# A change to a kernel

A Trainium2 kernel in raw Bass. Each change is traced through the code before it is run; then its result is given, and at the end why.

## The inputs

From the reference program:

~~~python
D_MODEL = 1024
BATCH = 1
SEQ = 512
DEPTH = 2
EXPAND = 2
D_INNER = EXPAND * D_MODEL
N_MEM = 256
EPS = 1e-6
NEG = -1e30
BIG = 1e30
POOL_WINDOWS = (2, 4, 8, 16)
POOL_WIDTH = 3 * D_INNER // 8
POOL_GROUP = POOL_WIDTH // len(POOL_WINDOWS)
RET_HEADS = 4
RET_DK = 128
RET_DV = 192
RET_CHUNK = 128
ROPE_BASE = 10000.0
MEM_HEADS = 4
MEM_DH = 128
MEM_WIDTH = MEM_HEADS * MEM_DH
NSA_HEADS = 12
NSA_KV = 2
NSA_HPG = NSA_HEADS // NSA_KV
NSA_DH = 128
CMP_BLOCK = 32
CMP_STRIDE = 16
CMP_HIDDEN = 256
SLC_BLOCK = 64
SLC_TOPK = 8
WINDOW = 512
NSA_QBLOCK = 32
REL_BUCKETS = 32
REL_MAX_DIST = 128
EVEN_SPLITS = (POOL_WIDTH, RET_HEADS * RET_DK, RET_HEADS * RET_DK, RET_HEADS * RET_DV, MEM_WIDTH, D_INNER)
ODD_SPLITS = (NSA_HEADS * NSA_DH,) + (NSA_KV * NSA_DH,) * 6 + (3 * NSA_HEADS, MEM_WIDTH, D_INNER)
EVEN_COLS = sum(EVEN_SPLITS)
ODD_COLS = sum(ODD_SPLITS)
DEPTH_2 = 1
FOURIER_WIDTH = D_MODEL // 2
FOURIER_GROUPS = 4
SSM_WIDTH = D_MODEL // 2
SSM_GROUP_CH = 16
def setup_inputs(seed=0):
    out = dict(first_inputs(seed))
    for name, value in second_inputs(seed + 1).items():
        if name != "x":
            out[name + "_2"] = value
    return out
def setup_inputs(seed=0):
    import zlib
    import numpy as np
    out = dict(_drawn_inputs(seed))
    spreads = {}
    factors = {'mem_norm_g': 5.456,
     'od_cmp_pe': 2.803,
     'od_cmp_b1': 46.024,
     'mix_norm_g_2': 2.912,
     'ssm_A_re_2': 64.0,
     'router_group_b_2': 15.666,
     'router_expert_b_2': 20.141,
     'final_norm_g_2': 8.107,
     'ssm_B_re_2': 2.764,
     'ssm_B_im_2': 2.688,
     'ssm_C_re_2': 2.878,
     'ssm_C_im_2': 2.97,
     'ffn_norm_g_2': 4.013}
    for name, (base, spread) in spreads.items():
        noise = np.random.default_rng([zlib.crc32(name.encode()), seed]).standard_normal(out[name].shape)
        drawn = base * np.exp(spread * noise) if base else spread * noise
        out[name] = __import__('jax').numpy.asarray(drawn.astype(out[name].dtype))
    for name, factor in factors.items():
        out[name] = (out[name] * factor).astype(out[name].dtype)
    return out
~~~

## The kernel

This version passes the check below. Parts that the changes do not touch are left out, as marked.

~~~python
from contextlib import ExitStack, contextmanager
import numpy as np
import concourse.bass as bass
from concourse import mybir
ALU = mybir.AluOpType
ACT = mybir.ActivationFunctionType
AX_X = mybir.AxisListType.X
F32 = mybir.dt.float32
F32R = mybir.dt.float32r
I32 = mybir.dt.int32
U32 = mybir.dt.uint32
P = 128
S = 512
NT = S // P
D = 1024
KD = D // P
EPS = 1e-6
BIG = 1e30
POOL_W, N_WIN = 768, 4
WINDOWS = (2, 4, 8, 16)
PG = POOL_W // N_WIN
PH = PG // 2
RH, RDK, RDV = 4, 128, 192
MH, MDH, N_MEM = 4, 128, 256
# ... lines 25 to 27 left out
NH, NKV, DH = 12, 2, 128
# ... lines 29 to 34 left out
GP = SG // 2
# ... lines 36 to 38 left out
DE = 512
KE = DE // P
SLOTS = 64
# ... lines 42 to 44 left out
SLOT = 4096
RING, NRING = 0, 3
# ... lines 47 to 49 left out
U0 = Y0 + 8192
Z0 = U0 + 8192
# ... lines 52 to 55 left out
def shape_constants():
# ... lines 57 to 70 left out
    band = []
# ... lines 72 to 102 left out
def view(k, off, *shape):
    n = int(np.prod(shape))
    ap = [t[:, off - lo:off - lo + n] for lo, hi, t in k.mem if lo <= off and off + n <= hi][0]
    if len(shape) == 2:
        return ap.rearrange("p (a b) -> p a b", a=shape[0])
    if len(shape) == 3:
        return ap.rearrange("p (a b c) -> p a b c", a=shape[0], b=shape[1])
    if len(shape) == 4:
        return ap.rearrange("p (a b c d) -> p a b c d", a=shape[0], b=shape[1], c=shape[2])
    return ap
def rounded(k, name, off, a, b):
    home = k.nc.alloc_sbuf_tensor_at(name, [P, a * b], F32R, offset=k.base + 4 * off).ap()
# ... lines 115 to 126 left out
        self.sem, self.n = sem, 0
    def inc(self, ins, by=1):
# ... lines 129 to 156 left out
        self.ps = ctx.enter_context(nc.psum_tensor("ps", [P, 8, 512], F32))
# ... lines 158 to 167 left out
        self.misc = C0 + 256
    def lasting_sem(self, name):
        return self.ctx.enter_context(self.nc.semaphore(name))
    def sem(self, name):
        s = self.nc.alloc_semaphore(name)
        self.phase_sems.append(s)
        return s
# ... lines 175 to 190 left out
    def link(self, eng, ins, which=None):
        c = which or self.dve_step
        c.inc(ins)
        eng.wait_ge(c.sem, c.n)
    def slot(self, n):
        return RING + ((n + (n >= 4)) % NRING) * SLOT
def weight_chunks(k):
    d = k.d
    w = []
    def cols(phase, src, lo, n):
# ... lines 201 to 227 left out
        use = PHASES.index(k.chunks[n][0])
# ... lines 229 to 243 left out
        self.i, self.n, self.what, self.col, self.width, self.turned, self.t = i, n, what, col, width, turned, t
        self.last, self.done, self.evac, self.place = last, done, evac, place
        self.bank = i % 8
# ... lines 247 to 249 left out
    for c, (what, lo, n, turned) in enumerate(table):
# ... lines 251 to 293 left out
        self.what, self.col, self.width, self.turned, self.t = what, col, width, turned, t
        self.evac, self.place, self.bank = evac, place, 4 * (block % 2) + t
class SplitProjection:
    def __init__(self, k, name, table, src, on_act=(), after=None):
        self.k, self.after = k, after
# ... lines 299 to 303 left out
        for n, (what, lo, w, turned) in enumerate(self.table):
# ... lines 305 to 312 left out
        self.loaded = [k.sem(f"{name}_piece_loaded{i}") for i in range(2)]
# ... lines 314 to 325 left out
    def sync(self, sp, begun=0):
# ... lines 327 to 332 left out
    def scalar_split(self, act, n):
        if n < len(self.table):
            act.wait_ge(self.loaded[n % 2], 16 * (n // 2 + 1))
            if n >= 2:
                act.wait_ge(self.group_done, self.upto[n - 2])
            elif self.after:
                act.wait_ge(self.after.group_done, self.after.upto[n - 2])
            act.copy(self.part(n, 0), self.raw(n)).then_inc(self.high, 1)
    def vector_split(self, dve, n):
        if n < len(self.table):
            dve.wait_ge(self.high, n + 1)
            dve.tensor_tensor(self.part(n, 1), self.raw(n), self.part(n, 0).bitcast(F32),
                              ALU.subtract).then_inc(self.low, 1)
# ... lines 346 to 378 left out
class Norm:
# ... lines 380 to 384 left out
        self.sd = k.stat[:, stat + 2 * T:stat + 3 * T]
        self.rs = k.stat[:, stat + 3 * T:stat + 4 * T]
        self.squared, self.mean, self.root = k.sem(name + "_squared"), k.sem(name + "_mean"), k.sem(name + "_root")
        self.normed, self.turned, self.ready = k.sem(name + "_normed"), k.sem(name + "_turned"), k.sem(name + "_uT")
        self.low = k.sem(name + "_low_ready")
        self.prior = prior
    def scalar_sums(self, act, loaded=None):
        for m in range(self.T):
# ... lines 393 to 396 left out
            ins = act.activation(self.scratch, self.src[:, m, :], ACT.Square, accum_out=self.ss[:, m:m + 1])
# ... lines 398 to 410 left out
    def tensor_turn(self, pe, normed=None):
        if normed is None:
            pe.wait_ge(self.normed, self.T)
        for kk in range(KD):
# ... lines 415 to 424 left out
    def scalar_high(self, act):
        for kk in range(KD):
            act.wait_ge(self.turned, kk + 1)
            act.activation(self.k.u_parts[:, 0, kk, :], self.k.ps[:, kk, :], ACT.Copy,
                           scale=self.gT[:, kk:kk + 1]).then_inc(self.ready, 1)
    def vector_low(self, dve):
        for kk in range(KD):
# ... lines 432 to 435 left out
    def scalar_out(self, act):
        for kk in range(KD):
            act.wait_ge(self.turned, (kk | 1) + 1)
            act.activation(self.uT[:, kk, :], self.turned_to(kk), ACT.Copy,
                           scale=self.gT[:, kk:kk + 1]).then_inc(self.ready, 1)
# ... lines 441 to 445 left out
        self.normed = [view(k, Y0 + 2048 * i + 1024, D) for i in range(2)]
        self.gains = [view(k, Y0 + 2048 * (2 + i) + 1024, D) for i in range(len(gains))]
        self.ss, self.sd, self.rs = ([k.stat[:, 12 * i + 4 * j:12 * i + 4 * j + 4] for i in range(2)] for j in range(3))
# ... lines 449 to 600 left out
def mem_in(k):
# ... lines 602 to 607 left out
    k.mv = [view(k, Z0 + 10240, MT, 512), view(k, Z0 + 12288, MT, 512)]
    const_loaded, ident_loaded, gain_loaded = (k.sem(n) for n in ("const_loaded", "ident_loaded", "gain_loaded"))
    pp = Prep(k)
    table, hot, tab = view(k, Y0 + 2048, NH), view(k, Y0 + 2064, 2048), view(k, Y0 + 4112, 2048)
# ... lines 612 to 618 left out
    with k.block() as block:
# ... lines 620 to 715 left out
        def _(dve):
# ... lines 717 to 725 left out
            def take_read_out():
                for i in range(4):
                    dve.wait_ge(pp.c_T, i + 1)
                    by_half = k.ps[:, (7, 0, 1, 2)[i], :].rearrange("p (q a c) -> p q a c", a=2, c=SC)
                    for a in range(2):
                        half = slice(SN * a, SN * (a + 1))
                        ins = dve.tensor_scalar(pp.CT[half, i // 2, GP * (i % 2):GP * (i % 2 + 1), :], by_half[half, :, a, :],
# ... lines 733 to 812 left out
def even_in(k):
    nc, d = k.nc, k.d
    x_nat = view(k, H0, NT, D)
    za = view(k, H0, NT, POOL_W)
    rq, rk = view(k, Z0, NT, 512), view(k, Z0 + 2048, NT, 512)
    rv = view(k, Z0 + 4096, NT, RH * RDV)
# ... lines 819 to 832 left out
    with k.block() as block:
# ... lines 834 to 868 left out
        def _(act):
            turn.scalar_high(act)
            pr.scalar_split(act, 0)
            for g in pr.groups:
                if g.t == 0:
                    pr.scalar_split(act, g.n + 1)
                if g.t == 0 and g.part and 1 <= g.block <= 4:
                    s, bank = g.block - 1, 4 * ((g.block + 1) % 2)
                    for i in range(4):
# ... lines 878 to 880 left out
                        act.copy(W1[i // 2][:, i % 2, :], k.ps[:, bank + i, :]).then_inc(w_out, 1)
# ... lines 882 to 891 left out
        def _(dve):
# ... lines 893 to 895 left out
            for g in pr.groups:
# ... lines 897 to 902 left out
                if g.what in ("rq", "rk"):
                    dve.wait_ge(pr.emptied["dve"], g.place - 1)
                    tab = 0 if g.what == "rq" else 2
# ... lines 906 to 915 left out
                    ins = dve.tensor_tensor(o[:, :, 64:128], o[:, :, 64:128], tmp, ALU.add)
                elif g.what == "xq":
                    ins = dve.tensor_scalar(k.xqT[:, g.col // P + g.t, :], bank, -(MDH ** -0.5), None, ALU.mult)
                else:
                    dst = za if g.what == "za" else rv
                    ins = dve.tensor_copy(dst[:, g.t, g.col:g.col + g.width], bank)
                ins.then_inc(pr.emptied["dve"], 1)
class MemAttention:
    def __init__(self, k, name, layer, xqT, scratch, stat):
        self.k, self.mk, self.mv, self.xqT = k, k.mk[layer], k.mv[layer], xqT
# ... lines 926 to 929 left out
        self.scored, self.low, self.exped, self.turned, self.copied, self.mixed, self.stored = (
            k.sem(f"{name}_{n}") for n in ("scored", "low", "exped", "turned", "copied", "mixed", "stored"))
        self.steps = [(h, t) for h in range(MH) for t in range(NT)]
    def tensor(self, pe, guest=None):
        k, n = self.k, len(self.steps)
        for u in range(n + 3):
            if guest:
                guest(u)
            if u < n:
# ... lines 939 to 941 left out
                pe.matmul(k.ps[:, u % 2, 0:N_MEM], self.xqT[:, h, t * P:(t + 1) * P], self.mk[:, h, :],
                          start=True, stop=True).then_inc(self.scored, 1)
            if 2 <= u < n + 2:
                v = u - 2
                pe.wait_ge(self.exped, v + 1)
                if v >= 2:
                    pe.wait_ge(self.copied, v - 1)
# ... lines 949 to 952 left out
            if u >= 3:
                v = u - 3
                h = self.steps[v][0]
                pe.wait_ge(self.copied, v + 1)
                if v >= 2:
                    pe.wait_ge(self.stored, v - 1)
# ... lines 959 to 961 left out
                mm.then_inc(self.mixed, 1)
    def scalar(self, act, guest=None):
        for u in range(len(self.steps) + 3):
# ... lines 965 to 971 left out
            if u >= 4:
                act.wait_ge(self.stored, u - 3)
            act.activation(self.p[:, u % 3, :], self.k.ps[:, u % 2, 0:N_MEM], ACT.Exp, scale=-1.0,
                           bias=self.st[:, u % 4, 0:1], accum_out=self.st[:, u % 4, 1:2]).then_inc(self.exped, 1)
    def vector(self, dve, guest=None):
        k, n = self.k, len(self.steps)
        for u in range(n + 3):
            if guest:
                guest(u)
            if u < n:
                dve.wait_ge(self.scored, u + 1)
# ... lines 983 to 985 left out
            if 2 <= u < n + 2:
                v = u - 2
                dve.wait_ge(self.turned, v + 1)
                if v >= 2:
                    dve.wait_ge(self.mixed, v - 1)
                dve.tensor_copy(self.pT[:, v % 2, :, :], k.ps[:, 2 + v % 2, 0:N_MEM]
                                .rearrange("p (m q) -> p m q", m=MT)).then_inc(self.copied, 1)
            if u >= 3:
                v = u - 3
                h, t = self.steps[v]
                dve.wait_ge(self.mixed, v + 1)
                k.link(dve, dve.reciprocal(self.st[:, v % 4, 2:3], self.st[:, v % 4, 1:2]))
                ys = self.y[:, t, 1536 + h * MDH:1536 + (h + 1) * MDH]
                dve.scalar_tensor_tensor(out=ys, in0=k.ps[:, 4 + v % 2, 0:MDH], scalar=self.st[:, v % 4, 2:3],
                                         in1=ys, op0=ALU.mult, op1=ALU.mult).then_inc(self.stored, 1)
def even_mix(k):
    nc, d = k.nc, k.d
    za = view(k, H0, NT, POOL_W)
    rq, rk = view(k, Z0, NT, 512), view(k, Z0 + 2048, NT, 512)
    rv = view(k, Z0 + 4096, NT, RH * RDV)
    rqT, rkT = view(k, U0, RH, S), view(k, U0 + 2048, RH, S)
    decay = view(k, U0 + 4096, RH, S)
    att = view(k, Z0, 2, NT, S)
    pooled = [view(k, U0 + 7168, 2, S), view(k, H0 + 3072, 2, S)]
# ... lines 1010 to 1034 stand in the diff
        @block.tensor
        def _(pe):
            for i in range(2 * RH):
                src = rq if i % 2 == 0 else rk
# ... lines 1039 to 1155 stand in the diff
    PA, PD = view(k, PREP, 2, 2 * GP, L + 1), view(k, PREP + 576, 2, 2 * GP, L + 1)
    CT = view(k, PREP + 1152, 2, 2 * GP, SC)
    tmpV = view(k, PREP + 2176, GP // 4, L + 1, SC)
    V = view(k, V0, 2 * 2, GP, (L + 1) * SC)
    pool.dma_start(view(k, PREP, 1152), k.keep_dram[:, 0:1152]).then_inc(loaded, 16)
    pool.dma_start(view(k, PREP + 1152, 1024), k.ct_dram).then_inc(loaded, 16)
    pool.wait_ge(loaded, 32)
    for dr in range(2):
        pw = (PA, PD)[dr]
        for q4 in range(4):
            q = slice(GP * dr + 4 * q4, GP * dr + 4 * q4 + 4)
# ... lines 1167 to 1175 left out
            k.link(pool, pool.tensor_tensor(o_im, o_im, tmpV, ALU.subtract), step)
def out_projection(k, name, h_dram, spill, gains, loaded_ahead, split_ahead, table=False):
# ... lines 1178 to 1181 left out
    turned, high, low, loaded, added, spilled = (
        k.sem(f"{name}_{n}") for n in ("turned", "y_high", "y_low", "h_loaded", "added", "spilled"))
# ... lines 1184 to 1193 left out
    with k.block() as block:
# ... lines 1195 to 1200 left out
        def _(pool):
            pool.dma_start(h, h_dram.rearrange("(m p) n -> p m n", p=P)).then_inc(loaded, 16)
# ... lines 1203 to 1234 left out
        def _(act):
            for n in range(KI // HALF):
                if n >= split_ahead:
                    pr.scalar_split(act, n)
                for kk in range(HALF * n, HALF * (n + 1)):
                    act.wait_ge(turned, kk + 1)
                    act.copy(parts[kk // KD][:, 0, kk % KD, :], k.ps[:, turned_bank(kk), :]).then_inc(high, 1)
# ... lines 1242 to 1248 left out
        def _(dve):
            for n in range(KI // HALF):
                if n >= split_ahead:
                    pr.vector_split(dve, n)
                for kk in range(HALF * n, HALF * (n + 1)):
                    dve.wait_ge(high, kk + 1)
                    dve.tensor_tensor(parts[kk // KD][:, 1, kk % KD, :], k.ps[:, turned_bank(kk), :],
                                      parts[kk // KD][:, 0, kk % KD, :].bitcast(F32), ALU.subtract).then_inc(low, 1)
            dve.wait_ge(loaded, 16)
            dve.memset(tail.eps, EPS).then_inc(tail.eps_set, 1)
# ... lines 1259 to 1268 left out
def odd_in(k):
# ... lines 1270 to 1295 left out
    with k.block() as block:
# ... lines 1297 to 1367 left out
        def _(act):
            for g in pr.groups:
# ... lines 1370 to 1386 left out
                if g.what == "vwgl":
                    act.copy(k.vw[:, g.t, :], bank[:, 0:256])
                    ins = act.activation(k.gsig[:, g.t, :], bank[:, 256:292], ACT.Sigmoid)
                else:
                    ins = act.activation(y[:, g.t, g.col:g.col + g.width], bank, ACT.Silu)
                ins.then_inc(pr.emptied["act"], 1)
        @block.vector
        def _(dve):
            for g in pr.groups:
# ... lines 1396 to 1402 left out
                if g.t == 0 and g.part and FIRST <= g.block < TURN:
                    r, bank = g.block - FIRST, 4 * ((g.block + 1) % 2)
                    dve.wait_ge(sum_mm, r + 1)
                    for kv in range(2):
                        s = k.ps[tokens[kv], bank, 0:CMP_HID]
                        if r:
                            dve.wait_ge(sum_out, r)
                            ins = dve.tensor_tensor(raw[tokens[kv]], raw[tokens[kv]], s, ALU.add)
                        else:
                            ins = dve.tensor_copy(raw[tokens[kv]], s)
# ... lines 1413 to 1427 left out
                if g.what == "q":
                    ins = dve.tensor_scalar(k.qT[:, g.col // P + g.t, :], bank, -(DH ** -0.5), None, ALU.mult)
                elif g.what == "xq":
                    ins = dve.tensor_scalar(k.xqT[:, g.col // P + g.t, :], bank, -(MDH ** -0.5), None, ALU.mult)
                elif g.what == "kcvc":
                    for half in range(2):
                        dst = k.kc2[:, g.t // NKV, half, g.t % NKV, :].rearrange("p (j l) -> p j l", l=16)
                        ins = dve.tensor_tensor(dst, bank.rearrange("p (j l) -> p j l", l=16),
                                                spread(k.posT[:, g.t // NKV, half, :], 1, S // 16), ALU.add)
                elif g.turned:
                    ins = dve.tensor_copy({"ks": k.ksT, "kw": k.kwT}[g.what][:, g.t, :], bank)
                else:
                    ins = dve.tensor_copy(k.vs[:, g.t, :], bank)
                ins.then_inc(pr.emptied["dve"], 1)
def nsa(k):
# ... lines 1443 to 1465 left out
    scored, low, exped, turned, cop_a, cop_v, mixed, stored = (
# ... lines 1467 to 1477 left out
    with k.block() as block:
# ... lines 1479 to 1618 left out
        def _(dve):
# ... lines 1620 to 1630 left out
            def scale(t):
# ... lines 1632 to 1646 left out
            for u in range(n + 3):
# ... lines 1648 to 1666 left out
                if u >= 3:
# ... lines 1668 to 1677 left out
                    ys = y[:, t, h * DH:(h + 1) * DH]
# ... lines 1679 to 1952 left out
class SplitOut:
# ... lines 1954 to 1959 left out
    def scalar(self, act, n):
        wait_chunk(self.k, act, self.first + n)
        for j in range(4):
            at = slice(2 * j, 2 * j + 2)
            act.copy(self.parts[n][0][:, at, :], self.raw[n][:, at, :]).then_inc(self.high[n], 1)
    def vector(self, dve, n, j):
        at = slice(2 * j, 2 * j + 2)
        dve.wait_ge(self.high[n], j + 1)
        dve.tensor_tensor(self.parts[n][1][:, at, :], self.raw[n][:, at, :], self.parts[n][0][:, at, :].bitcast(F32),
                          ALU.subtract).then_inc(self.low[n], 1)
def mix_mid(k):
    nc, d = k.nc, k.d
    ys, gyT = view(k, H0, NT, 512), view(k, H0 + 2048, 4, S)
# ... lines 1973 to 1992 left out
    with k.block() as block:
        @block.sync
        def _(sp):
            sp.dma_start(ys, k.ys_dram.rearrange("(m p) n -> p m n", p=P)).then_inc(ys_in, 16)
# ... lines 1997 to 2048 left out
        def _(act):
            act.wait_ge(k.four_joined, 1)
            act.copy(ft[0], k.FT).then_inc(ft_high, 1)
            k.last_sums(act)
            wait_chunk(k, act, first)
            for kk in range(4):
                act.copy(w4[0][:, kk, :], raw[0][:, kk, :]).then_inc(w4_high, 1)
            wait_chunk(k, act, first + 1)
            act.copy(w5[0], raw[1]).then_inc(w5_high, 1)
# ... lines 2058 to 2060 left out
            for c in range(4):
                act.wait_ge(gy_ok, c + 1)
                act.copy(gy[0][:, c, :], gyT[:, c, :]).then_inc(gy_high, 1)
            wait_chunk(k, act, first + 2)
            for kk in range(4):
                act.copy(w6[0][:, kk, :], raw[2][:, kk, :]).then_inc(w6_high, 1)
            for c in range(4):
# ... lines 2068 to 2070 left out
                act.copy(sg[0][:, c, :], sgT[:, c, :]).then_inc(sg_high, 1)
            k.split_out.scalar(act, 0)
        @block.vector
        def _(dve):
# ... lines 2075 to 2089 left out
            dve.tensor_tensor(w5[1], raw[1], w5[0].bitcast(F32), ALU.subtract).then_inc(w5_low, 1)
# ... lines 2091 to 2111 left out
            for b, (m, n) in enumerate(blocks):
# ... lines 2113 to 2121 left out
                dve.tensor_tensor(dst, dst, tmp[:, b % 2, :], ALU.add).then_inc(p_ok, 1)
                if b % 2:
                    k.split_out.vector(dve, 0, b // 2)
            dve.wait_ge(p_ok, 8)
HOMES = (Y0, Y0 + SLOT, N0, U0, U0 + SLOT, RING + 2 * SLOT, RING, RING + SLOT, H0)
N_HOMES = len(HOMES)
def expert_source(k, e, i):
# ... lines 2129 to 2135 stand in the diff
    return EPG * (FOUR * half + s) + j
def part_at(i, r):
    return 6 * (i // 2) + (2 * (i % 2) + r if r < 2 else 4 + i % 2)
def expert_view(k, n):
    shape = (KD, DE) if n % 6 < 4 else (2, 2, D)
# ... lines 2141 to 2147 stand in the diff
def on_pool(n):
    return n >= N_HOMES and (n - N_HOMES) % 6 >= 4
def part_sem(k, n):
    if on_pool(n):
        at = n - N_HOMES
        return k.late_loaded[2 * (at // 6 % 2) + at % 6 - 4], sum(on_pool(i) for i in range(n % 12, n + 1, 12))
    return k.part_loaded[n % N_HOMES], sum(not on_pool(i) for i in range(n % N_HOMES, n + 1, N_HOMES))
def wait_expert_part(k, eng, n):
    sem, count = part_sem(k, n)
    eng.wait_ge(sem, 16 * count)
def mix_out(k):
# ... lines 2159 to 2161 left out
    hT = [view(k, o, KD, P) for o in (Z0 + 9216, k.misc)]
# ... lines 2163 to 2177 left out
    before = view(k, R0 + 744, P)
# ... lines 2179 to 2188 left out
    ss, sd, rs, eps = (k.stat[:, 4 * i:4 * i + 4] for i in range(4))
    first = first_chunk(k, "mix_out")
    k.x3_stored = k.lasting_sem("x3_stored")
    k.part_loaded = [k.lasting_sem(f"expert_part_loaded{i}") for i in range(N_HOMES)]
# ... lines 2193 to 2203 left out
    with k.block() as block:
        @block.sync
        def _(sp):
            sp.dma_start(h, k.h_dram[1].rearrange("(m p) n -> p m n", p=P)).then_inc(h_in, 16)
            sp.dma_start(gain, d["ffn_norm_g_2"].to_broadcast([P, D])).then_inc(small, 16)
# ... lines 2209 to 2212 left out
            sp.dma_start(br[:, 0:EG], d["router_group_b_2"].to_broadcast([P, EG])).then_inc(small, 16)
            sp.dma_start(br[:, EG:], d["router_expert_b_2"].to_broadcast([P, NE])).then_inc(small, 16)
# ... lines 2215 to 2327 left out
        def _(act):
            for kk in range(KD):
                act.wait_ge(m_T, kk + 1)
                act.copy(mT_high[:, kk, :], k.ps[:, kk, :]).then_inc(m_a, 1)
# ... lines 2332 to 2353 left out
        def _(dve):
# ... lines 2355 to 2368 left out
            def norm(m):
                dve.wait_ge(rooted, m + 1)
                k.link(dve, dve.reciprocal(rs[:, m:m + 1], sd[:, m:m + 1]))
                dve.scalar_tensor_tensor(out=hn[:, m, :, :].rearrange("p k c -> p c k"),
                                         in0=h[:, m, :].rearrange("p (c k) -> p c k", k=KD), scalar=rs[:, m:m + 1],
                                         in1=gain.rearrange("p (c k) -> p c k", k=KD), op0=ALU.mult, op1=ALU.mult
                                         ).then_inc(gained, 1)
            def low(m):
                dve.wait_ge(hn_high, m + 1)
                dve.tensor_tensor(k.hn_parts[:, 1, m, :, :], hn[:, m, :, :],
                                  k.hn_parts[:, 0, m, :, :].bitcast(F32), ALU.subtract).then_inc(hn_low, 1)
# ... lines 2380 to 2409 left out
            dve.memset(eps, EPS).then_inc(eps_set, 1)
# ... lines 2411 to 2445 left out
            dve.tensor_tensor(eg, lg[:, :, 0:EG], spread(tops[:, :, 0], 2, EG), ALU.subtract).then_inc(ge_ok, 1)
            dve.tensor_tensor(sm[:, 3, :], tops_e[:, :, 1], tops_e[:, :, 0], ALU.subtract).then_inc(ex_in, 1)
            dve.wait_ge(ge_out, 1)
            k.link(dve, dve.tensor_reduce(sm[:, 4, :], eg, AX_X, ALU.add))
class Route:
# ... lines 2451 to 2466 left out
    def weights(self, dve):
# ... lines 2468 to 2492 left out
STORES = 2
def moe(k):
    nc, ps = k.nc, k.ps
# ... lines 2496 to 2507 left out
    stored = [k.sem(f"moe_stored{i}") for i in range(STORES)]
# ... lines 2509 to 2511 left out
    with k.block() as block:
# ... lines 2513 to 2522 left out
        def _(pool):
            for e in range(n_pairs):
# ... lines 2525 to 2532 left out
                pool.indirect_dma_start(k.y_dram, bass.IndirectOffsetOnAxis(ap=k.slot_row[:, e:e + 1].bitcast(U32), axis=0),
                                        yn[:, e % STORES, :], None, bounds_check=2 * S - 1, oob_is_err=False
                                        ).then_inc(stored[e % STORES], 16)
            last.gpsimd(pool)
        @block.tensor
        def _(pe):
# ... lines 2539 to 2557 left out
                    for m in range(NT):
                        mm = pe.matmul(ps[:, PLACE, 2 * i:2 * i + 2], picks[:, q % 2, m, P * i:P * (i + 1)],
                                       k.slot_table[:, :, m, expert_at(FOUR * q)], start=m == 0, stop=m == NT - 1)
                mm.then_inc(place_mm, 1)
            def hidden(e, bank, w, done):
                x = xT[:, e // FOUR % 2, :, SLOTS * (e % FOUR):SLOTS * (e % FOUR + 1)]
                for kk in range(KD):
# ... lines 2565 to 2572 stand in the diff
                    mm = pe.matmul(ps[:, ROWS, 0:NE], k.ones, k.M[:, m, :], start=m == 0, stop=m == NT - 1)
                mm.then_inc(k.count_done, 1)
            def result(pair):
                if pair == 0:
                    pe.wait_ge(count_out, 1)
                pe.wait_ge(aT_ready, 2 * pair + 2)
                if pair:
# ... lines 2580 to 2583 left out
                for c in range(2):
                    for h in range(2):
                        for j in range(2):
                            for i in range(2):
                                mm = pe.matmul(ps[SLOTS * i:SLOTS * (i + 1), ROWS + c, :],
                                               aT[:, i, j, SLOTS * h:SLOTS * (h + 1)], w[i][:, h, j, 512 * c:512 * (c + 1)],
# ... lines 2590 to 2619 left out
        def _(act):
            def rows(pair):
                act.wait_ge(y_done, pair + 1)
                if pair >= STORES:
                    act.wait_ge(stored[pair % STORES], 16 * (pair // STORES))
                for c in range(2):
                    act.copy(yn[:, pair % STORES, 512 * c:512 * (c + 1)], ps[:, ROWS + c, :]).then_inc(rows_ready, 1)
# ... lines 2627 to 2688 left out
class MoreBlocks:
    def __init__(self, k, y_done, rows_ready, stored):
# ... lines 2691 to 2706 left out
        self.homes = [view(k, RING + SLOT * i, *((KD, DE) if i < 2 else (KE, D))) for i in range(3)]
        (self.listed, self.loaded, self.picked, self.x_done, self.x_ready, self.gu_done, self.silu_done, self.a_ready,
         self.y_done, self.y_ready, self.turned, self.rows_ready, self.stored, self.placed) = (
            k.sem("more_" + n) for n in
            ("listed", "loaded", "picked", "x_done", "x_ready", "hidden_done", "silu_done", "a_ready", "y_done",
             "y_ready", "turned", "rows_ready", "stored", "placed"))
# ... lines 2713 to 2725 left out
    def sync(self, sp):
        d = self.k.d
        def step(b):
            since(sp, self.y_done, b)
            e = sp.value_load(self.ids[0:1, bass.ds(b, 1)].bitcast(I32), min_val=0, max_val=NE - 1)
            for i, w in enumerate((d["expert_w_gate_2"], d["expert_w_up_2"], d["expert_w_down_2"])):
                if i < 2:
# ... lines 2733 to 2741 stand in the diff
        self.if_any(sp, body)
    def vector(self, dve):
        k, ps, table, prod, ids, base, upto = self.k, self.k.ps, self.table, self.prod, self.ids, self.base, self.upto
        list_step, number, want, want0 = self.list_step, self.number, self.want, self.want0
        def tt(o, a, b, op):
            k.link(dve, dve.tensor_tensor(o, a, b, op), list_step)
        def step(b):
            e = dve.value_load(ids[0:1, bass.ds(b, 1)].bitcast(I32), min_val=0, max_val=NE - 1)
            since(dve, self.x_done, b)
            dve.tensor_copy(want0, k.rk[:, :, bass.ds(e, 1)].rearrange("p t o -> p (t o)")).then_inc(self.picked, 1)
            dve.tensor_copy(self.place, k.slot_table[:, :, :, bass.ds(e, 1)].rearrange("p i t o -> p i (t o)"))
            dve.wait_ge(self.picked, 3 * b + 1)
            dve.tensor_scalar(want, want0, base[:, bass.ds(b, 1)], None, ALU.subtract).then_inc(self.picked, 1)
            dve.wait_ge(self.picked, 3 * b + 2)
            dve.tensor_tensor(self.pick, spread(k.iota1, 1, NT), spread(want, 2, SLOTS), ALU.is_equal
# ... lines 2757 to 2759 left out
            since(dve, self.stored, 16 * b)
            of = ps[0:SLOTS, 7, 0:2]
# ... lines 2762 to 2764 left out
            dve.tensor_tensor(self.to[0:SLOTS].bitcast(U32), self.at[0:SLOTS], of[:, 0:1], ALU.add).then_inc(self.placed, 1)
            dve.wait_ge(self.silu_done, b + 1)
            dve.tensor_tensor(self.aT, self.sg, ps[:, 1, KE * SLOTS:], ALU.mult).then_inc(self.a_ready, 1)
            dve.wait_ge(self.y_done, b + 1)
            dve.tensor_copy(self.yT, ps[:, 2, :]).then_inc(self.y_ready, 1)
        def body():
# ... lines 2771 to 2778 left out
            tt(base, number, base, ALU.subtract)
            k.link(dve, dve.tensor_scalar(base, base, 1.0, float(SLOTS), ALU.add, ALU.mult), list_step)
# ... lines 2781 to 2784 left out
    def tensor(self, pe):
        k, ps, homes, xT, aT, yT = self.k, self.k.ps, self.homes, self.xT, self.aT, self.yT
        def step(b):
            pe.wait_ge(self.picked, 3 * b + 3)
            for kk in range(KD):
                for m in range(NT):
                    for part in range(2):
                        pe.matmul(ps[:, 0, SLOTS * kk:SLOTS * (kk + 1)], k.hn_parts[:, part, m, kk, :],
                                  self.pick[:, m, :], start=m + part == 0, stop=m == NT - 1 and part == 1)
            for m in range(NT):
                mm = pe.matmul(ps[0:SLOTS, 7, 0:2], self.pick[:, m, :], self.place[:, :, m], start=m == 0, stop=m == NT - 1)
            mm.then_inc(self.x_done, 1)
            pe.wait_ge(self.x_ready, b + 1)
            pe.wait_ge(self.loaded, 48 * b + 48)
# ... lines 2799 to 2805 stand in the diff
                                       start=kk == 0, stop=kk == KD - 1)
            mm.then_inc(self.gu_done, 1)
            pe.wait_ge(self.a_ready, b + 1)
            w = homes[2]
            for kk in range(KD):
                for f in range(KE):
                    mm = pe.matmul(ps[:, 2, SLOTS * kk:SLOTS * (kk + 1)], w[:, f, kk * P:(kk + 1) * P],
                                   aT[:, SLOTS * f:SLOTS * (f + 1)], start=f == 0, stop=f == KE - 1)
# ... lines 2814 to 2816 left out
            for kk in range(KD):
                tr = pe.matmul(ps[0:SLOTS, 5 + kk // 4, P * (kk % 4):P * (kk % 4 + 1)],
                               yT[:, SLOTS * kk:SLOTS * (kk + 1)], k.ident, start=True, stop=True)
            tr.then_inc(self.turned, 1)
        self.if_any(pe, lambda: self.blocks(pe, step))
    def scalar(self, act):
        k, ps, yn = self.k, self.k.ps, self.yn
        def step(b):
            act.wait_ge(self.gu_done, b + 1)
            act.activation(self.sg, ps[:, 1, 0:KE * SLOTS], ACT.Silu).then_inc(self.silu_done, 1)
            act.wait_ge(self.turned, b + 1)
            since(act, self.stored, 16 * b)
            act.copy(yn[0:SLOTS], ps[0:SLOTS, 5:7, :].rearrange("p b n -> p (b n)")).then_inc(self.rows_ready, 1)
        self.if_any(act, lambda: self.blocks(act, step))
    def gpsimd(self, pool):
        k = self.k
        def step(b):
            pool.wait_ge(self.placed, 2 * b + 2)
            pool.wait_ge(self.rows_ready, b + 1)
            pool.indirect_dma_start(k.y_dram, bass.IndirectOffsetOnAxis(ap=self.to[0:SLOTS].bitcast(U32), axis=0),
                                    self.yn[0:SLOTS], None, bounds_check=2 * S - 1, oob_is_err=False
                                    ).then_inc(self.stored, 16)
        def body():
            for b in range(XB):
                step(b)
            pool.wait_ge(self.stored, 16 * XB)
        self.if_any(pool, body)
class Finish:
    def __init__(self, k, more):
# ... lines 2846 to 2850 left out
        self.ss, self.sd, self.rs, self.eps, self.dummy = s[:, 0:4], s[:, 4:8], s[:, 8:12], s[:, 12:13], s[:, 13:14]
        self.loaded = [k.sem(f"last_loaded{i}") for i in range(2 * NT)]
# ... lines 2853 to 2858 left out
    def sync(self, sp):
# ... lines 2860 to 2869 left out
        for m in range(NT):
            for c in range(2):
                sp.dma_start(self.rows[c][:, m, :], y[:, c, m, :]).then_inc(self.loaded[2 * m + c], 16)
# ... lines 2873 to 2890 left out
    def vector(self, dve):
        k, x3 = self.k, self.x3
        def scale(m):
# ... lines 2894 to 2900 left out
        dve.memset(self.eps, EPS).then_inc(self.eps_set, 1)
        dve.wait_ge(self.x_in, 16)
        for m in range(NT):
            for c in range(2):
                dve.wait_ge(self.loaded[2 * m + c], 16)
# ... lines 2906 to 2919 left out
        k.ys_dram = nc.dram_tensor("ys", (S, 512), F32, kind="Internal").ap()
# ... lines 2921 to 2964 left out
~~~

## The check

Each version is built for the chip and then run in the instruction-level simulator with its race detector on. The run must end, and the outputs must be finite and agree with the reference within bounds. A version can fail by a data race, a semaphore race, a deadlock, NaN or inf, wrong values, a read of memory that it has not written, or a refusal by the build. The simulator fills memory that was never written with NaN and refuses most reads of bytes that still belong to an earlier tile.

## Change 1, to the kernel above

~~~diff
--- before.py
+++ after.py
@@ -1010,25 +1010,29 @@
     band = view(k, Z0 + 13312, N_WIN * 3, P)
     pool_w = view(k, Z0 + 14848, N_WIN, 2, PG)
     pscale = view(k, Z0 + 16384, POOL_W)
-    ln = view(k, k.misc + 1024, 2, RDV)
     bn = view(k, k.misc + 1408, 2, NT, 6)
     mv = view(k, k.misc + 1456, 2, NT, 2)
     sd = view(k, k.misc + 1472, 2, NT, 3)
     ptmp = view(k, U0 + 6144, 2, PG)
     y = view(k, Y0, NT, D_IN)
     ma = MemAttention(k, "mem_e", 0, k.xqT, k.misc, k.misc + 1536)
-    tab, turned, copied_a, copied_v, scored, decayed, mixed, ln_in, ln_root, ln_out = (
-        k.sem("ret_" + n) for n in ("tables", "turned", "copied_act", "copied_dve", "scored", "decayed", "mixed",
-                                    "moments", "root", "normed"))
-    pool_in, pooled_by, pool_mm, pool_out = (k.sem("pool_" + n) for n in ("banded", "copied", "mixed", "stored"))
+    decay_in, turned, copied_a, copied_v, scored, decayed, mixed, ln_in, ln_root, ln_taken, ln_inverse = (
+        k.sem("ret_" + n) for n in ("decay", "turned", "copied_act", "copied_dve", "scored", "decayed", "mixed",
+                                    "moments", "root", "centred", "inverse"))
+    band_in, pool_w_in, pscale_in, pool_in, pooled_by, pool_mm, pool_out = (
+        k.sem("pool_" + n) for n in ("band", "weights", "scale", "banded", "copied", "mixed", "stored"))
+    score_at = [k.ps[:, 0, :], k.ps[:, 1, 0:384], k.ps[:, 2, 0:256], k.ps[:, 1, 384:512]]
+    halves = [(b, (t % 2) * RDV) for b in (0, 1) for t in range(2)]
+    mix_at = [k.ps[:, 4 + b, o:o + RDV] for b, o in halves]
+    pool_at = [k.ps[:, 6 + b, o:o + PG] for b, o in halves]
     k.out_pr = ahead = SplitProjection(k, "even_out", column_blocks(("h", 0, D, 512, False)), d["ev_w_out"][0])
     with k.block() as block:
         @block.sync
         def _(sp):
-            sp.dma_start(view(k, U0 + 4096, 2048), d["decay"]).then_inc(tab, 16)
-            sp.dma_start(view(k, Z0 + 13312, 1536), d["band"]).then_inc(tab, 16)
-            sp.dma_start(pool_w[0:PH], d["ev_pool_w"][0].rearrange("g (h c) n -> c g h n", h=2)).then_inc(tab, 16)
-            sp.dma_start(pscale, d["ev_pool_scale"].to_broadcast([P, POOL_W])).then_inc(tab, 16)
+            sp.dma_start(view(k, U0 + 4096, 2048), d["decay"]).then_inc(decay_in, 16)
+            sp.dma_start(view(k, Z0 + 13312, 1536), d["band"]).then_inc(band_in, 16)
+            sp.dma_start(pool_w[0:PH], d["ev_pool_w"][0].rearrange("g (h c) n -> c g h n", h=2)).then_inc(pool_w_in, 16)
+            sp.dma_start(pscale, d["ev_pool_scale"].to_broadcast([P, POOL_W])).then_inc(pscale_in, 16)
             load_weights(k, sp, "even_mix")
             for n in range(2):
                 ahead.begin(sp, n)
@@ -1039,117 +1043,135 @@
                 for m in range(NT):
                     t = pe.transpose(k.ps[:, i, m * P:(m + 1) * P], src[:, m, (i // 2) * P:(i // 2 + 1) * P], k.ident)
                 t.then_inc(turned, 1)
-            pe.wait_ge(copied_a, RH)
-            pe.wait_ge(copied_v, RH)
-            for h in range(RH + 1):
-                if h < RH:
-                    for kt in range(NT):
-                        if h:
-                            pe.wait_ge(decayed, NT * (h - 1) + kt + 1)
-                        pe.matmul(k.ps[:, kt, kt * P:S], rkT[:, h, kt * P:(kt + 1) * P], rqT[:, h, kt * P:S],
-                                  start=True, stop=True).then_inc(scored, 1)
-                if h:
-                    g = h - 1
-                    pe.wait_ge(decayed, NT * (g + 1))
-                    if g >= 2:
-                        pe.wait_ge(ln_out, g - 1)
-                    for t in range(NT):
-                        bank = 4 + 2 * (g % 2) + t // 2
-                        o = (t % 2) * RDV
-                        for kt in range(t + 1):
-                            mm = pe.matmul(k.ps[:, bank, o:o + RDV], att[:, g % 2, kt, t * P:(t + 1) * P],
-                                           rv[:, kt, g * RDV:(g + 1) * RDV], start=kt == 0, stop=kt == t)
-                    mm.then_inc(mixed, 1)
-            pe.wait_ge(ln_out, RH)
-            pe.wait_ge(tab, 16 * 4)
-            for g in range(N_WIN):
-                for c in range(2):
-                    i = 2 * g + c
-                    if i >= 2:
-                        pe.wait_ge(pooled_by, i - 1)
-                    for t in range(NT):
-                        o = k.ps[0:PH, i % 2, t * P:(t + 1) * P]
-                        ch = slice(i * PH, (i + 1) * PH)
-                        if t:
-                            pe.matmul(o, za[:, t - 1, ch], band[:, 3 * g + 2, :], start=True, stop=False)
-                        mm = pe.matmul(o, za[:, t, ch], band[:, 3 * g + (t > 0), :], start=t == 0, stop=True)
-                    mm.then_inc(pool_in, 1)
+            def score(h):
+                if h == 0:
+                    pe.wait_ge(copied_a, 2)
+                    pe.wait_ge(copied_v, 1)
+                for kt in range(NT):
+                    if h:
+                        pe.wait_ge(decayed, NT * (h - 1) + kt + 1)
+                    pe.matmul(score_at[kt], rkT[:, h, kt * P:(kt + 1) * P], rqT[:, h, kt * P:S],
+                              start=True, stop=True).then_inc(scored, 1)
+            def mix(h):
+                pe.wait_ge(decayed, NT * (h + 1))
+                if h == 0:
+                    pe.wait_ge(copied_a, RH)
+                    pe.wait_ge(copied_v, RH)
+                else:
+                    pe.wait_ge(ln_taken, h)
                 for t in range(NT):
-                    u = NT * g + t
-                    pe.wait_ge(pooled_by, 2 * g + 2)
-                    if u >= 4:
-                        pe.wait_ge(pool_out, u - 3)
+                    for kt in range(t + 1):
+                        mm = pe.matmul(mix_at[t], att[:, h % 2, kt, t * P:(t + 1) * P],
+                                       rv[:, kt, h * RDV:(h + 1) * RDV], start=kt == 0, stop=kt == t)
+                mm.then_inc(mixed, 1)
+            def pool_band(i):
+                if i == 0:
+                    pe.wait_ge(band_in, 16)
+                    pe.wait_ge(copied_v, 2)
+                else:
+                    pe.wait_ge(pooled_by, i)
+                for t in range(NT):
+                    o = k.ps[0:PH, 3, t * P:(t + 1) * P]
+                    ch = slice(i * PH, (i + 1) * PH)
+                    if t:
+                        pe.matmul(o, za[:, t - 1, ch], band[:, 3 * (i // 2) + 2, :], start=True, stop=False)
+                    mm = pe.matmul(o, za[:, t, ch], band[:, 3 * (i // 2) + (t > 0), :], start=t == 0, stop=True)
+                mm.then_inc(pool_in, 1)
+            def pool_mix(g):
+                if g == 0:
+                    pe.wait_ge(pool_w_in, 16)
+                pe.wait_ge(pooled_by, 2 * g + 2)
+                for t in range(NT):
+                    if g:
+                        pe.wait_ge(pool_out, NT * (g - 1) + t + 1)
                     for c in range(2):
-                        mm = pe.matmul(k.ps[:, 2 + u % 4, 0:PG], pooled[g % 2][0:PH, c, t * P:(t + 1) * P],
-                                       pool_w[0:PH, g, c, :], start=c == 0, stop=c == 1)
+                        mm = pe.matmul(pool_at[t], pooled[g % 2][0:PH, c, t * P:(t + 1) * P], pool_w[0:PH, g, c, :],
+                                       start=c == 0, stop=c == 1)
                     mm.then_inc(pool_mm, 1)
-            pe.wait_ge(pool_out, N_WIN * NT)
+            score(0)
+            for h in range(RH):
+                pool_band(2 * h)
+                mix(h)
+                pool_band(2 * h + 1)
+                if h < RH - 1:
+                    score(h + 1)
+                pool_mix(h)
+            pe.wait_ge(ln_taken, RH)
             ma.tensor(pe)
         @block.scalar
         def _(act):
             for h in range(RH):
                 act.wait_ge(turned, 2 * h + 1)
                 act.copy(rqT[:, h, :], k.ps[:, 2 * h, :]).then_inc(copied_a, 1)
-            for h in range(RH):
-                act.wait_ge(ln_in, h + 1)
-                act.activation(sd[:, h % 2, :, 1], sd[:, h % 2, :, 0], ACT.Sqrt).then_inc(ln_root, 1)
-                if 1 <= h <= 2:
-                    ahead.scalar_split(act, h - 1)
-            for i in range(2 * N_WIN):
+            def take_band(i):
                 act.wait_ge(pool_in, i + 1)
                 if i >= 4:
                     act.wait_ge(pool_mm, NT * (i // 2 - 1))
-                act.copy(pooled[(i // 2) % 2][0:PH, i % 2, :], k.ps[0:PH, i % 2, :]).then_inc(pooled_by, 1)
+                act.copy(pooled[(i // 2) % 2][0:PH, i % 2, :], k.ps[0:PH, 3, :]).then_inc(pooled_by, 1)
+            for h in range(RH):
+                take_band(2 * h)
+                take_band(2 * h + 1)
+                act.wait_ge(ln_in, h + 1)
+                act.activation(sd[:, h % 2, :, 1], sd[:, h % 2, :, 0], ACT.Sqrt).then_inc(ln_root, 1)
+                act.wait_ge(ln_taken, h + 1)
+                act.wait_ge(ln_inverse, h + 1)
+                for t in range(NT):
+                    ys = y[:, t, POOL_W + h * RDV:POOL_W + (h + 1) * RDV]
+                    act.activation(ys, ys, ACT.Copy, scale=sd[:, h % 2, t, 2:3])
+                if h < 2:
+                    ahead.scalar_split(act, h)
             ma.scalar(act)
         @block.vector
         def _(dve):
             for h in range(RH):
                 dve.wait_ge(turned, 2 * h + 2)
                 dve.tensor_copy(rkT[:, h, :], k.ps[:, 2 * h + 1, :]).then_inc(copied_v, 1)
-            dve.wait_ge(tab, 16 * 4)
-            dve.wait_ge(turned, 2 * RH)
-            for h in range(RH + 1):
-                if h < RH:
-                    for kt in range(NT):
-                        dve.wait_ge(scored, NT * h + kt + 1)
-                        if h >= 2 and kt == 0:
-                            dve.wait_ge(mixed, h - 1)
-                        dve.tensor_tensor(att[:, h % 2, kt, kt * P:S], k.ps[:, kt, kt * P:S],
-                                          decay[:, h, 0:S - kt * P], ALU.mult).then_inc(decayed, 1)
-                if h:
-                    g = h - 1
-                    dve.wait_ge(mixed, h)
-                    o = [k.ps[:, 4 + 2 * (g % 2) + t // 2, (t % 2) * RDV:(t % 2 + 1) * RDV] for t in range(NT)]
-                    for t in range(NT):
-                        ins = dve.bn_stats(bn[:, g % 2, t, :], o[t])
-                    k.link(dve, ins)
-                    for t in range(NT):
-                        ins = dve.bn_aggr(mv[:, g % 2, t, :], bn[:, g % 2, t, :])
-                    k.link(dve, ins)
-                    dve.tensor_scalar(sd[:, g % 2, :, 0], mv[:, g % 2, :, 1], EPS, None, ALU.add).then_inc(ln_in, 1)
-                    dve.wait_ge(ln_root, g + 1)
-                    k.link(dve, dve.reciprocal(sd[:, g % 2, :, 2], sd[:, g % 2, :, 1]))
-                    for t in range(NT):
-                        ys = y[:, t, POOL_W + g * RDV:POOL_W + (g + 1) * RDV]
-                        k.link(dve, dve.tensor_scalar(ln[:, t % 2, :], o[t], mv[:, g % 2, t, 0:1],
-                                                      sd[:, g % 2, t, 2:3], ALU.subtract, ALU.mult))
-                        ins = dve.tensor_tensor(ys, ys, ln[:, t % 2, :], ALU.mult)
-                        if t < NT - 1:
-                            k.link(dve, ins)
-                    ins.then_inc(ln_out, 1)
-                    dve.wait_ge(ln_out, g + 1)
-            for g in range(N_WIN):
+            def decay_by(h):
+                if h == 0:
+                    dve.wait_ge(decay_in, 16)
+                    dve.wait_ge(turned, 2 * RH)
+                if h >= 2:
+                    dve.wait_ge(mixed, h - 1)
+                for kt in range(NT):
+                    dve.wait_ge(scored, NT * h + kt + 1)
+                    dve.tensor_tensor(att[:, h % 2, kt, kt * P:S], score_at[kt], decay[:, h, 0:S - kt * P], ALU.mult
+                                      ).then_inc(decayed, 1)
+            def norm(h):
+                dve.wait_ge(mixed, h + 1)
+                for t in range(NT):
+                    ins = dve.bn_stats(bn[:, h % 2, t, :], mix_at[t])
+                k.link(dve, ins)
+                for t in range(NT):
+                    ins = dve.bn_aggr(mv[:, h % 2, t, :], bn[:, h % 2, t, :])
+                k.link(dve, ins)
+                dve.tensor_scalar(sd[:, h % 2, :, 0], mv[:, h % 2, :, 1], EPS, None, ALU.add).then_inc(ln_in, 1)
+                for t in range(NT):
+                    ys = y[:, t, POOL_W + h * RDV:POOL_W + (h + 1) * RDV]
+                    ins = dve.scalar_tensor_tensor(out=ys, in0=mix_at[t], scalar=mv[:, h % 2, t, 0:1], in1=ys,
+                                                   op0=ALU.subtract, op1=ALU.mult)
+                ins.then_inc(ln_taken, 1)
+                dve.wait_ge(ln_root, h + 1)
+                dve.reciprocal(sd[:, h % 2, :, 2], sd[:, h % 2, :, 1]).then_inc(ln_inverse, 1)
+            def pool_gate(g):
+                if g == 0:
+                    dve.wait_ge(pscale_in, 16)
                 for t in range(NT):
                     u = NT * g + t
                     dve.wait_ge(pool_mm, u + 1)
                     if u >= 2:
                         dve.wait_ge(pool_out, u - 1)
                     ys = y[:, t, g * PG:(g + 1) * PG]
-                    k.link(dve, dve.tensor_tensor(ptmp[:, u % 2, :], k.ps[:, 2 + u % 4, 0:PG],
-                                                  pscale[:, g * PG:(g + 1) * PG], ALU.mult))
+                    k.link(dve, dve.tensor_tensor(ptmp[:, u % 2, :], pool_at[t], pscale[:, g * PG:(g + 1) * PG],
+                                                  ALU.mult))
                     dve.tensor_tensor(ys, ys, ptmp[:, u % 2, :], ALU.mult).then_inc(pool_out, 1)
-                if 1 <= g <= 2:
-                    ahead.vector_split(dve, g - 1)
+            decay_by(0)
+            for h in range(RH):
+                norm(h)
+                if h < RH - 1:
+                    decay_by(h + 1)
+                pool_gate(h)
+                if h < 2:
+                    ahead.vector_split(dve, h)
             ma.vector(dve)
 V0 = Z0 + 8192
 def read_out_table(k, pool, loaded, step):
@@ -2129,7 +2151,7 @@
     w = (k.d["expert_w_gate_2"], k.d["expert_w_up_2"], k.d["expert_w_down_2"])[i][0, e]
     if i < 2:
         return w.rearrange("(p k) n -> p (k n)", p=P)
-    return w.rearrange("(h p j) n -> p h (j n)", h=2, p=P)
+    return w.rearrange("(p f) n -> p (f n)", p=P)
 def expert_at(i):
     q, s = divmod(i, FOUR)
     j, half = divmod(q, 2)
@@ -2141,7 +2163,7 @@
     return view(k, HOMES[n % N_HOMES], *shape)
 def load_expert_part(k, eng, n):
     pair, r = divmod(n, 6)
-    home = view(k, HOMES[n % N_HOMES], SLOT) if r < 4 else view(k, HOMES[n % N_HOMES], 2, 2 * D)
+    home = view(k, HOMES[n % N_HOMES], SLOT)
     sem, _ = part_sem(k, n)
     source = expert_source(k, expert_at(2 * pair + r // 2), r % 2) if r < 4 else expert_source(k, expert_at(2 * pair + r - 4), 2)
     eng.dma_start(home, source).then_inc(sem, 16)
@@ -2565,8 +2587,9 @@
                     if done is gate_done and e == 0:
                         pe.wait_ge(k.first_taken, kk // 2 + 1)
                     for h in range(2):
-                        mm = pe.matmul(ps[SLOTS * h:SLOTS * (h + 1), bank, 0:256], x[:, kk, :],
-                                       w[:, kk, 256 * h:256 * (h + 1)], start=kk == 0, stop=kk == KD - 1)
+                        mm = pe.matmul(ps[SLOTS * h:SLOTS * (h + 1), bank, 0:256].rearrange("s (c j) -> s c j", j=2),
+                                       x[:, kk, :], w[:, kk, :].rearrange("p (c h j) -> p h c j", h=2, j=2)[:, h],
+                                       start=kk == 0, stop=kk == KD - 1)
                 mm.then_inc(done, 1)
             def count():
                 for m in range(NT):
@@ -2733,9 +2756,8 @@
                     sp.dma_start(self.homes[i].rearrange("p k n -> p (k n)"),
                                  w[0][bass.ds(e, 1)].rearrange("e (p k) n -> p (e k n)", p=P)).then_inc(self.loaded, 16)
                 else:
-                    sp.dma_start(self.homes[i].rearrange("p (h j) n -> p h (j n)", h=2),
-                                 w[0][bass.ds(e, 1)].rearrange("e (h p j) n -> p (e h) (j n)", h=2, p=P)
-                                 ).then_inc(self.loaded, 16)
+                    sp.dma_start(self.homes[i].rearrange("p f n -> p (f n)"),
+                                 w[0][bass.ds(e, 1)].rearrange("e (p f) n -> p (e f n)", p=P)).then_inc(self.loaded, 16)
         def body():
             sp.wait_ge(self.listed, 1)
             self.blocks(sp, step)
@@ -2799,7 +2821,7 @@
             for i in range(2):
                 w = homes[i]
                 for f in range(KE):
-                    cols = slice(256 * (f // 2) + f % 2, 256 * (f // 2 + 1), 2)
+                    cols = slice(f, DE, KE)
                     o = KE * SLOTS * i + SLOTS * f
                     for kk in range(KD):
                         mm = pe.matmul(ps[:, 1, o:o + SLOTS], w[:, kk, cols], xT[:, kk, :],
~~~

### Trace

1. Hunks in order.
- even_mix setup: `ln` goes. `tab` becomes `decay_in`, `band_in`, `pool_w_in` and `pscale_in`. `ln_out` becomes `ln_taken` and `ln_inverse`. New PSUM views are `score_at` (banks 0, 1, 2, 1), `mix_at` (banks 4, 4, 5, 5) and `pool_at` (banks 6, 6, 7, 7).
- Sync: one semaphore per table DMA.
- Tensor: score, pool_band, mix and pool_mix are interleaved per head, with the band in bank 3.
- Scalar: take_band, Sqrt, then a scale of `ys` in place.
- Vector: decay_by, norm, pool_gate.
- Experts: the down weight is loaded as `(p f) n`, hidden columns are regrouped in `moe`, and MoreBlocks takes `slice(f, DE, KE)`.

2. Table loads. Each semaphore has one DMA adding 16 and waiters at 16, so no partial count of two DMAs can meet a wait. Decay is waited for by the vector engine, band and pool weights by PE, and pscale by the vector engine, each before its first use. Closed.

3. Bank reuse after the transposes. Transpose i fills bank i; the scalar engine empties even banks and the vector engine odd ones. `score(0)` writes banks 0, 1, 2 after `copied_a` 2 (banks 0, 2) and `copied_v` 1 (bank 1). `pool_band(0)` writes bank 3 after `copied_v` 2. `mix(0)` writes 4 and 5 after both reach 4, which also covers 6 and 7. `att` lies over `rq` and `rk`, and `dve.wait_ge(turned, 2 * RH)` precedes the first write. Closed.

4. Could the interleave deadlock? PE runs score0, band0, mix0, band1, score1, poolmix0, band2, mix1. The vector engine runs decay0, norm0, decay1, gate0, norm1. norm0 waits for `ln_root` 1, which the scalar engine gives after take_band 0 and 1; band 1 needs only `pooled_by` 1 and follows mix0. Middle: take_band(4) waits for `pool_mm` 4, given by poolmix0. poolmix1 waits for `pool_out` 1 to 4, given by gate0 ahead of norm1. Last: take_band(6) waits for `pool_mm` 8, from poolmix1, and poolmix3 waits for `pooled_by` 8. No cycle appears in the printed lines.

5. `sd`, `ys` and `mv`. Sqrt h+2 overwrites column 1 after the scalar engine has met `ln_inverse` h+1. The reciprocal at h=2 rewrites column 2 after `ln_root` 3, and that Sqrt follows the scale activations of h=0 on the scalar engine's strict FIFO. The vector engine's `ys` write is ordered by `ln_taken` before the scalar engine scales it. The scaled columns are 768 to 1536; memory attention uses 1536 upward and the pool gate stays below 768. `mv` is linked before it serves as scalar. The arithmetic (o − mean)·y·rs is unchanged. Closed.

6. Removed `pool_out` wait before `ma.tensor`. Memory attention uses banks 0 to 5. Banks 0, 1, 2 were emptied by `decayed` 16 before mix3, bank 3 by `pooled_by` 8, and 4 and 5 by `ln_taken` 4. Banks 6 and 7 are not among its printed banks. Closed.

7. Expert permutation. In `moe`, half h, position 2c+j now holds hidden column 4c+2h+j. The weight view (2, 2, D) at [p, h, j] is row 4p+2h+j of `(p f) n`. The consumer pairs `aT[:, i, j, SLOTS*h...]` with `w[i][:, h, j, ...]`; the old layout needed position 2p+j of half h, so the pairing stands. Output [64, 128, 2] meets moving [128, 128, 2]. MoreBlocks: columns f, f+4, ... give partition p column 4p+f, matching row 4p+f. Home and source are both 4096 elements per partition. Closed.

8. Score banks. `score_at` places kt=1 at bank 1 columns 0:384 and kt=3 at bank 1 columns 384:512. For h=0 PE issues all four matmuls with `.then_inc(scored, 1)` and no wait between them. The vector engine passes `dve.wait_ge(scored, NT * h + kt + 1)` at 2 and reads bank 1 while nothing holds PE from writing kt=3 into bank 1. For h=1 PE's kt=3 waits for `decayed` 4, a count from head 0, so it is not ordered against the read of kt=1 of head 1 either. Does another line close it? The opposite direction is closed: score(h+1) follows mix(h), whose `pe.wait_ge(decayed, NT * (h + 1))` covers every read of head h. The forward direction has no such line. Bytes are disjoint, but the Trainium skill's PSUM page says a TensorE write and a VectorE read in one bank and quadrant collide even at disjoint columns, and asks for guarding by bank. The before version gave each kt its own bank.

9. Pool banks. `pool_at` puts t=0 and t=1 in bank 6 at offsets 0 and 192, and t=2 and t=3 in bank 7. pool_mix(0) increments `pool_mm` after t=0 and goes on to t=1 with no wait. The vector engine, at `pool_mm` 1, reads bank 6 through `tensor_tensor(ptmp...)` while PE may write bank 6. At g=1, PE needs `pool_out` 1 to write t=0 in bank 6, while the vector engine may be reading t=1 of g=0 there if it lags; PE then waits per t only. The before version rotated four banks, `2 + u % 4`. `mix_at` is safe by contrast: `mixed` rises only after all four tiles, and mix(h+1) waits for `ln_taken`.

10. Accumulation bits. A `start=True` for t=1 in bank 6 clears the bits there, but t=0's group is already finished, and `mix_at` completes t before t+1. Bank sharing therefore costs no sums through the bits. Where the `ahead` splits write stands in left-out lines and cannot be settled.

11. Weighing. Values, counts and layouts hold throughout the printed lines. What stands is the pair of same-bank, same-quadrant accesses by PE and the vector engine with no wait ordering them: bank 1 in the first head's scores, met first, then banks 6 and 7 in the pool mix. Actual overlap depends on timing, since kt=0's multiply delays the vector engine while PE issues kt=2 and kt=3, but nothing in the code enforces the gap. The forecast is a data race in the form of a PSUM bank conflict, with some chance that no overlap is reported.

Verdict before the run: it fails with a data race (chance of passing: 35 in 100).

### Result

The version failed with a data race.

~~~text
PsumBankConflict: PSUM bank conflict (core 0): DVE READ(ps) and the earlier PE WRITE(ps) both use PSUM bank 1, partitions 0-31, and nothing orders them: the earlier instruction is PE instruction #1323 and engine DVE is only synchronized with PE instructions through #1321.
Prior Instruction I-2370 :  PE Matmult out=[dt.float32@ps_set+896:[[4096, 128], [1, 128]]] in=[dt.float32@mem_u_set+384:[[25600, 128], [1, 128]], dt.float32@mem_u_set+2432:[[25600, 128], [1, 128]]] start_tensor_calc=True stop_tensor_calc=True tile_size=(128, 128) tile_position=(0, 0)  update:S[ret_scored]++1
Current Instruction I-2851 : DVE TensorTensor wait:S[ret_scored]>=2 out=[dt.float32@mem_u_set+8832:[[25600, 128], [1, 384]]] in=[dt.float32@ps_set+512:[[4096, 128], [1, 384]], dt.float32@mem_u_set+4096:[[25600, 128], [1, 384]]] op=AluOpType.mult  update:S[ret_decayed]++1
~~~

## Trying a fix

Step 8 found it: PE #1323 writes kt=3 at `ps_set+896`, while DVE, synchronized through #1321 by `ret_scored` >= 2, reads kt=1 at `ps_set+512`, both bank 1. The repair must count by bank, there and in step 9's pool banks, in both directions.

~~~diff
--- before.py
+++ after.py
@@ -1084,5 +1084,5 @@
                 for t in range(NT):
                     if g:
-                        pe.wait_ge(pool_out, NT * (g - 1) + t + 1)
+                        pe.wait_ge(pool_out, NT * (g - 1) + (t | 1) + 1)
                     for c in range(2):
                         mm = pe.matmul(pool_at[t], pooled[g % 2][0:PH, c, t * P:(t + 1) * P], pool_w[0:PH, g, c, :],
@@ -1134,5 +1134,5 @@
                     dve.wait_ge(mixed, h - 1)
                 for kt in range(NT):
-                    dve.wait_ge(scored, NT * h + kt + 1)
+                    dve.wait_ge(scored, NT * h + (NT if kt else 1))
                     dve.tensor_tensor(att[:, h % 2, kt, kt * P:S], score_at[kt], decay[:, h, 0:S - kt * P], ALU.mult
                                       ).then_inc(decayed, 1)
@@ -1158,5 +1158,5 @@
                 for t in range(NT):
                     u = NT * g + t
-                    dve.wait_ge(pool_mm, u + 1)
+                    dve.wait_ge(pool_mm, NT * g + (t | 1) + 1)
                     if u >= 2:
                         dve.wait_ge(pool_out, u - 1)
~~~

The kt=1 read now follows the kt=3 write. Each pool read follows both writes of its bank, and each rewrite follows both reads of the previous group. The larger counts form no cycle: `score` never waits for its own head's multiplies, and `pool_mix(g)` needs only `pool_gate(g - 1)`. The remaining risk is a hidden fault in the earlier `ahead` splits, whose buffers stand in left-out lines, or in the regrouped expert views. A pass is more likely than not. Chance of passing: 86 in 100.

The patched version passed the check.

The pass confirms that no reported conflict remains; the patched version was not run on a chip. The patch cures the fault. It gives up the overlap of the kt=1 multiply with the kt=2 and kt=3 matmuls, and pairs the pool waits. No run tested the pool edits alone. The forecast's "needs only `pool_gate(g - 1)`" is false: `pool_mix` also waits for `pooled_by` and, at g=0, `pool_w_in`. Score reuse needed no edit, since `mix` waits for `decayed`.

## Why change 1 failed

The rule that decides the case is one bank and quadrant, one engine at a time. It comes from the Trainium skill's PSUM page, where a TensorE write with a VectorE read is an error even at disjoint columns. Before the change `k.ps[:, kt, kt * P:S]` gave each kt its own bank, so a count per tile was also a count per bank. A chip would be harmed whenever the two accesses overlap in time; that overlap was not run there.

The trace in hindsight. Step 8 decided it, and its facts about the shared bank and the missing forward order hold.

The result settles step 11's doubt about a reported overlap: the checker objects to missing order. Step 9's second fault in banks 6 and 7 stands in the failing code, though the first run stopped before it and no run showed it alone. The patched version lacks it: both `(t | 1) + 1` counts wait by pairs. Step 10 left the `ahead` splits open on left-out lines; the pass shows no fault from them under this check.

To carry over. When a change packs several matmul outputs into one PSUM bank, check that each access to it by another engine is ordered against every matmul into the same bank and quadrant, not only against the one that writes its own columns. Either side may do the waiting: the reader may wait for the matmul, or the matmul may wait for the read.
